# A change to a kernel

A Trainium2 kernel in Tile for eight cores. Each change is traced through the code before it is run; then its result is given, and at the end why.

## The inputs

From the reference program:

~~~python
D_MODEL = 1024
BATCH = 1
SEQ = 256
DEPTH = 1
HEAD_DIM = 64
MOBA_HEADS = 8
SB_HEADS = 8
MOBA_WIDTH = MOBA_HEADS * HEAD_DIM
SB_WIDTH = SB_HEADS * HEAD_DIM
MOBA_BLOCK = 256
MOBA_TOPK = 3
MOBA_Q_CHUNK = 16
SB_Q_BLOCK = 128
MEM_TOKENS = 256
X_HEADS = 4
X_HEAD_DIM = 128
X_WIDTH = X_HEADS * X_HEAD_DIM
D_FF = 4 * D_MODEL
IN_COLS = 3 * MOBA_WIDTH + 3 * SB_WIDTH + 2 * D_MODEL
RMS_EPS = 1e-6
NEG = -1e30
kernel_name = "hybrid_moba_stickbreak_gated_block"
_drawn_inputs = setup_float32
def setup_float32(seed: int = 0) -> dict:
    key = jax.random.key(0)
    ks = jax.random.split(key, 20)
    def w(k, shape, fan_in):
        return jax.random.normal(k, shape, jnp.float32) * (fan_in ** -0.5)
    def gain(k, shape):
        return 1.0 + 0.02 * jax.random.normal(k, shape, jnp.float32)
    L = DEPTH
    return {
        "x": jax.random.normal(ks[0], (BATCH, SEQ, D_MODEL), jnp.float32),
        "mem": jax.random.normal(ks[1], (BATCH, MEM_TOKENS, D_MODEL), jnp.float32),
        "g_mix": gain(ks[2], (L, D_MODEL)),
        "w_in": w(ks[3], (L, D_MODEL, IN_COLS), D_MODEL),
        "w_br_moba": w(ks[4], (L, MOBA_WIDTH, D_MODEL), MOBA_WIDTH),
        "w_br_sb": w(ks[5], (L, SB_WIDTH, D_MODEL), SB_WIDTH),
        "w_out": w(ks[6], (L, D_MODEL, D_MODEL), D_MODEL),
        "g_cross": gain(ks[7], (L, D_MODEL)),
        "g_mem": gain(ks[8], (L, D_MODEL)),
        "w_xq": w(ks[9], (L, D_MODEL, X_WIDTH), D_MODEL),
        "w_xkv": w(ks[10], (L, D_MODEL, 2 * X_WIDTH), D_MODEL),
        "w_xo": w(ks[11], (L, X_WIDTH, D_MODEL), X_WIDTH),
        "g_mlp": gain(ks[12], (L, D_MODEL)),
        "w_up": w(ks[13], (L, D_MODEL, D_FF), D_MODEL),
        "w_down": w(ks[14], (L, D_FF, D_MODEL), D_FF),
        "g_final": gain(ks[15], (D_MODEL,)),
    }
def setup_float32(seed=0):
    import zlib
    import numpy as np
    out = dict(_drawn_inputs(seed))
    spreads = {}
    factors = {'g_mix': 5.273, 'g_cross': 8.0, 'g_mem': 8.0, 'g_mlp': 9.989, 'g_final': 8.056}
    for name, (base, spread) in spreads.items():
        noise = np.random.default_rng([zlib.crc32(name.encode()), seed]).standard_normal(out[name].shape)
        drawn = base * np.exp(spread * noise) if base else spread * noise
        out[name] = __import__('jax').numpy.asarray(drawn.astype(out[name].dtype))
    for name, factor in factors.items():
        out[name] = (out[name] * factor).astype(out[name].dtype)
    return out
def setup_inputs():
    return {k: jnp.asarray(v).astype(jnp.bfloat16) for k, v in setup_float32(0).items()}
~~~

## The kernel

This version passes the check below.

~~~python
from concourse import mybir, bass
from concourse import masks
from concourse.libnrt import PhysicalAddress, get_dma_mask_from_physical, logical_to_physical_core_id
BF = mybir.dt.bfloat16
F16 = mybir.dt.float16
F32 = mybir.dt.float32
ACT = mybir.ActivationFunctionType
OP = mybir.AluOpType
AX = mybir.AxisListType
ALL8 = ("core_a", "core_b", "hbm")
GROUPS = [list(range(8))]
EPS = 1e-6
def input_shard_spec():
    return {
        "w_br_moba": (None, None, ALL8),
        "w_br_sb": (None, None, ALL8),
        "w_out": (None, ALL8, None),
        "w_xkv": (None, None, ALL8),
        "w_up": (None, None, ALL8),
        "w_down": (None, ALL8, None),
    }
def kernel(tc, ins, outs):
    nc = tc.nc
    out = outs[0]
    x_d, mem_d, w_in = ins["x"][0], ins["mem"][0], ins["w_in"][0]
    w_qkv = w_in[:, 0:3072].rearrange("(p k) (t j h c) -> p k t j h c", k=8, t=2, j=3, h=8)
    w_gate = w_in[:, 3072:5120].rearrange("(p k) (t s c) -> p k t s c", k=8, t=2, s=8)
    with tc.manual_schedule(), tc.sbuf_pool(name="sb", bufs=1) as sb, tc.psum_pool(name="ps", bufs=7) as psp, tc.psum_pool(name="pw", bufs=1) as pwp:
        def T(name, shape, dt):
            return sb.tile(shape, dt, name=name)
        def PS(name, shape, dt=F32):
            return psp.tile(shape, dt, name=name, tag="ps")
        e0 = T("e0", [128, 8, 256], F16)
        e1 = [T("e1a", [128, 8, 128], F16), T("e1b", [128, 8, 128], F16)]
        e2 = [T("e2a", [128, 8, 128], F16), T("e2b", [128, 8, 128], F16)]
        e4 = [T("e4a", [128, 8, 128], BF), T("e4b", [128, 8, 128], BF)]
        e5 = [T("e5a", [128, 8, 128], BF), T("e5b", [128, 8, 64], BF), T("e5c", [128, 8, 64], BF)]
        e6 = e0[:].bitcast(BF)
        shared = [t[:] for t in [e0] + e1 + e2 + e4 + e5]
        with tc.collective(replica_groups=GROUPS, shared_outs=shared, sems=14) as cc:
            sem = cc.sems
            def gather(i, dst, src):
                n = cc.remote_dma_broadcast_einops(dst[:], src, remote_sem=sem[i], repeat="R p f -> S p R f")
                cc.wait_inc(sem[i], n, acquire=[dst[:]])
            def alltoall(i, dst, src):
                n = cc.remote_dma_broadcast_einops(dst[:], src, remote_sem=sem[i], rearrange="R p S f -> S p R f")
                cc.wait_inc(sem[i], n, acquire=[dst[:]])
            def after(dma, inst):
                tc.add_manual_dep(dma.ins, inst.ins.name, mybir.DependencyInfo(mybir.DependencyClass.Sync, mybir.DependencyReason.DATA))
            x_t = T("x_t", [128, 2, 1024], BF)
            xv = x_d.rearrange("(t p) d -> p t d", p=128)
            pid_s = nc.sync.partition_id()
            nc.scalar.dma_start(out=x_t[:, 0], in_=xv[:, 0])
            nc.scalar.dma_start(out=x_t[:, 1], in_=xv[:, 1])
            gmix = T("gmix", [128, 8], BF)
            nc.scalar.dma_start(out=gmix[:], in_=ins["g_mix"][0].rearrange("(p k) -> p k", k=8))
            nc.scalar.preload_act_table_set("natural_log_exp_and_others")
            wqk = [None, None]
            for t in (1, 0):
                wqk[t] = T("wqk%d" % t, [128, 8, 2, 64], BF)
                for j in range(2):
                    nc.sync.dma_start(out=wqk[t][:, :, j], in_=w_qkv[:, :, t, j, bass.ds(pid_s, 1), :].rearrange("p k a c -> p k (a c)"))
            wv = T("wv", [128, 8, 2, 64], BF)
            for t in (1, 0):
                nc.sync.dma_start(out=wv[:, :, t], in_=w_qkv[:, :, t, 2, bass.ds(pid_s, 1), :].rearrange("p k a c -> p k (a c)"))
            wg = T("wg", [128, 8, 2, 128], BF)
            for t in range(2):
                nc.sync.dma_start(out=wg[:, :, t], in_=w_gate[:, :, t, bass.ds(pid_s, 1), :].rearrange("p k a c -> p k (a c)"))
            mem_t = T("mem_t", [128, 2, 1024], BF)
            nc.sync.dma_start(out=mem_t[:, 0], in_=mem_d[0:128, :])
            wbr = T("wbr", [128, 8, 128], BF)
            nc.sync.dma_start(out=wbr[0:64], in_=ins["w_br_moba"][0].rearrange("(s d) c -> d s c", d=64))
            nc.sync.dma_start(out=wbr[64:128], in_=ins["w_br_sb"][0].rearrange("(s d) c -> d s c", d=64))
            nc.sync.dma_start(out=mem_t[:, 1], in_=mem_d[128:256, :])
            gmem = T("gmem", [128, 8], BF)
            nc.sync.dma_start(out=gmem[:], in_=ins["g_mem"][0].rearrange("(p k) -> p k", k=8))
            glr = T("glr", [16, 128], BF)
            nc.sync.dma_start(out=glr[0:8], in_=ins["g_cross"][0].rearrange("(k p) -> k p", p=128))
            nc.sync.dma_start(out=glr[8:16], in_=ins["g_mlp"][0].rearrange("(k p) -> k p", p=128))
            nones = T("nones", [128, 128], BF)
            nc.vector.memset(nones[:], -1.0)
            wz = T("wz", [128, 512], BF)
            nc.vector.memset(wz[:], 0.0)
            idb = T("idb", [128, 128], BF)
            masks.make_identity(nc, idb[:])
            id2 = T("id2", [128, 2, 256], BF)
            nc.vector.memset(id2[:], 0.0)
            ones_f = T("ones_f", [128, 128], F32)
            nc.vector.memset(ones_f[:], 1.0)
            ones_m = T("ones_m", [128, 128], BF)
            nc.vector.memset(ones_m[:], 1.0 / 1024)
            ones_h = T("ones_h", [128, 128], F16)
            nc.vector.memset(ones_h[:], 1.0)
            ss3 = T("ss3", [128, 2], F32)
            nc.vector.memset(ss3[:], 0.0)
            epst = T("epst", [128, 1], F32)
            nc.vector.memset(epst[:], EPS)
            ngm = T("ngm", [128, 128], BF)
            nc.vector.memset(ngm[:], 0.0)
            slopes = T("slopes", [128, 8], F32)
            for h in range(8):
                nc.vector.memset(slopes[:, h:h + 1], 2.0 ** (-(h + 1)))
            nsuf = T("nsuf", [128, 128], BF)
            nc.gpsimd.affine_select(out=nsuf[:], in_=nones[:], pattern=[[-1, 128]], compare_op=OP.is_ge, fill=0.0, base=0, channel_multiplier=1)
            nc.gpsimd.affine_select(out=ngm[:], in_=ngm[:], pattern=[[1, 128]], compare_op=OP.is_gt, fill=-1e30, base=0, channel_multiplier=-1)
            ali = T("ali", [128, 384], F32)
            nc.gpsimd.iota(ali[:, 0:128], pattern=[[1, 128]], base=0, channel_multiplier=-1, allow_small_or_imprecise_dtypes=True)
            nc.gpsimd.iota(ali[:, 128:384], pattern=[[1, 256]], base=-128, channel_multiplier=-1, allow_small_or_imprecise_dtypes=True)
            nc.gpsimd.affine_select(out=ali[:, 0:128], in_=ali[:, 0:128], pattern=[[-1, 128]], compare_op=OP.is_ge, fill=-1e32, base=0, channel_multiplier=1)
            nc.gpsimd.affine_select(out=ali[:, 128:384], in_=ali[:, 128:384], pattern=[[-1, 256]], compare_op=OP.is_ge, fill=-1e32, base=128, channel_multiplier=1)
            pid_p = nc.gpsimd.partition_id()
            gmem_f = T("gmem_f", [128, 8], F32)
            slope = T("slope", [128, 1], F32)
            nc.gpsimd.tensor_copy(slope[:], slopes[:, bass.ds(pid_p, 1)])
            ali_b = T("ali_b", [128, 384], BF)
            nc.gpsimd.tensor_scalar(ali_b[:], ali[:], slope[:], None, op0=OP.mult)
            sel = T("sel", [128, 2, 32], BF)
            nc.gpsimd.tensor_copy(id2[:, 0, 0:128], idb[:])
            nc.gpsimd.tensor_copy(id2[:, 1, 128:256], idb[:])
            nc.gpsimd.tensor_copy(sel[:], id2[:, :, bass.ds(pid_p * 32, 32)])
            warm = pwp.tile([128, 512], F32, name="warm", tag="pw")
            def keep_warm(n):
                for _ in range(n):
                    nc.tensor.matmul(warm[:], nones[:], wz[:], start=True, stop=True)
            keep_warm(5)
            idf = T("idf", [128, 128], F32)
            nc.vector.tensor_copy(idf[:], idb[:])
            idh = T("idh", [128, 128], F16)
            nc.vector.tensor_copy(idh[:], idb[:])
            gmix_f = T("gmix_f", [128, 8], F32)
            junk = T("junk", [128, 1024], F32)
            xss = T("xss", [128, 2], F32)
            rstd = T("rstd", [128, 2], F32)
            junk2 = T("junk2", [128, 1024], BF)
            nc.vector.scalar_tensor_tensor(junk2[:], x_t[:, 0], 1.0 / 1024, x_t[:, 0], OP.mult, OP.mult, accum_out=xss[:, 0:1])
            nc.vector.tensor_copy(gmix_f[:], gmix[:])
            nc.scalar.activation(junk[:], x_t[:, 1], ACT.Square, scale=1.0 / 32, accum_out=xss[:, 1:2])
            xg = T("xg", [128, 8, 256], F16)
            pts = [PS("pt", [128, 2, 256], BF) for _ in range(4)]
            for t in range(2):
                for k in range(8):
                    nc.tensor.transpose(pts[k // 2][:, k % 2, t * 128:t * 128 + 128], x_t[:, t, k::8], idb[:])
            diag = T("diag", [128, 2, 128], F32)
            def evac_x(k):
                if k >= 6:
                    nc.scalar.activation(xg[:, k], pts[k // 2][:, k % 2], ACT.Copy, scale=gmix_f[:, k:k + 1])
                else:
                    nc.vector.tensor_scalar(xg[:, k], pts[k // 2][:, k % 2], gmix_f[:, k:k + 1], None, op0=OP.mult)
            nc.scalar.activation(rstd[:], xss[:], ACT.Ln, bias=epst[:])
            nc.scalar.activation(rstd[:], rstd[:], ACT.Exp, scale=-0.5)
            for k in (0, 1, 2, 3, 6, 7):
                evac_x(k)
            for t in range(2):
                nc.vector.tensor_scalar(diag[:, t], idf[:], rstd[:, t:t + 1], None, op0=OP.mult)
            for k in (4, 5):
                evac_x(k)
            keep_warm(1)
            zps = PS("zps", [128, 384])
            nc.tensor.matmul(zps[:, 0:128], idb[:], ngm[:], start=True, stop=True)
            nc.tensor.matmul(zps[:, 256:384], idb[:], ngm[:], start=False, stop=True, skip_group_check=True)
            rps = PS("rps", [128, 256])
            qkp = {}
            def qk_mm(t, ks, first):
                for k in ks:
                    nc.tensor.matmul(qkp[t][:], wqk[t][:, k].rearrange("p j c -> p (j c)"), xg[:, k], start=(first and k == ks[0]), stop=(k == 5))
            qkp[1] = PS("qkp", [128, 256])
            qk_mm(1, (0, 1, 2), True)
            for t in range(2):
                nc.tensor.matmul(rps[:, t * 128:t * 128 + 128], ones_f[:], diag[:, t], start=True, stop=True)
            qk_mm(1, (3, 6, 7, 4, 5), False)
            rbc = T("rbc", [128, 256], F32)
            nc.scalar.copy(rbc[:], rps[:])
            qTs = [T("qTa", [128, 256], F32), T("qTb", [128, 256], F16)]
            kTs = [T("kTa", [128, 256], F32), T("kTb", [128, 256], F16)]
            for t in (1, 0):
                if t == 0:
                    qkp[t] = PS("qkp", [128, 256])
                    qk_mm(0, (0, 1, 2, 3, 6, 7, 4, 5), True)
                r0 = 64 * t
                nc.vector.scalar_tensor_tensor(qTs[t][r0:r0 + 64], qkp[t][0:64], 0.125, rbc[0:64], OP.mult, OP.mult)
                nc.vector.tensor_tensor(kTs[t][r0:r0 + 64], qkp[t][64:128], rbc[64:128], op=OP.mult)
            sps = [PS("sps", [128, 128]), PS("sps", [128, 256])]
            nc.tensor.matmul(sps[1][:], idb[:], ali_b[:, 128:384], start=True, stop=True)
            nc.tensor.matmul(sps[0][:], idb[:], ali_b[:, 0:128], start=True, stop=True)
            nc.tensor.matmul(zps[:, 0:256], kTs[1][64:128, 0:128], qTs[1][64:128, :], start=False, stop=True, skip_group_check=True)
            nc.tensor.matmul(zps[:, 256:384], kTs[1][64:128, 128:256], qTs[1][64:128, 128:256], start=False, stop=True, skip_group_check=True)
            vps = [PS("vps", [128, 128]) for _ in range(2)]
            def v_mm(t):
                for k in range(8):
                    nc.tensor.matmul(vps[t][:], xg[:, k, t * 128:t * 128 + 128], wv[:, k].rearrange("p t c -> p (t c)"), start=(k == 0), stop=(k == 7))
            v_mm(0)
            nc.tensor.matmul(sps[1][:], qTs[0][0:64, 128:256], kTs[0][0:64, :], start=False, stop=True, skip_group_check=True)
            nc.tensor.matmul(sps[0][:], qTs[0][0:64, 0:128], kTs[0][0:64, 0:128], start=False, stop=True, skip_group_check=True)
            az = T("az", [128, 384], F32)
            l_t = T("l_t", [128, 384], F16)
            r_hi = T("r_hi", [128, 384], BF)
            r_lo = T("r_lo", [128, 384], BF)
            nmx = T("nmx", [128, 2], F32)
            prc = T("prc", [128, 2], F32)
            psum_ = T("psum_", [128, 2], F32)
            p_t = T("p_t", [128, 384], F16)
            a_t = T("a_t", [128, 384], F16)
            v_t = T("v_t", [128, 2, 128], F16)
            tsl = (slice(0, 128), slice(128, 384))
            def suffix(lh, lo, rh):
                nc.tensor.matmul(zps[:, 0:384], lh[:], rh[:], start=False, stop=True, skip_group_check=True)
                nc.tensor.matmul(zps[:, 128:256], lo[:], rh[:, 256:384], start=False, stop=True, skip_group_check=True)
            def gate_mm(t, ks):
                for k in ks:
                    nc.tensor.matmul(gps[t][:], wg[:, k, t], xg[:, k], start=(k == 0), stop=(k == 7))
            r_f = T("r_f", [128, 384], F32)
            nc.scalar.activation(az[:], zps[:], ACT.Abs)
            nc.vector.tensor_scalar(r_f[:], zps[:], 0.0, None, op0=OP.max)
            nc.scalar.activation(az[:], az[:], ACT.Exp, scale=-1.0)
            nc.scalar.activation(l_t[:], az[:], ACT.Ln, bias=1.0)
            nc.vector.tensor_copy(r_hi[:], r_f[:])
            for t in (1, 0):
                nc.vector.tensor_reduce(nmx[:, t:t + 1], sps[t][:], axis=AX.X, op=OP.max, negate=True)
            nc.vector.tensor_tensor(r_lo[:], r_f[:], r_hi[:], op=OP.subtract)
            gps = [PS("gps", [128, 256]), PS("gps", [128, 256])]
            v_mm(1)
            suffix(nsuf, nones, r_hi)
            suffix(nsuf, nones, l_t)
            suffix(nsuf, nones, r_lo)
            nc.scalar.activation(v_t[:, 0], vps[0][:], ACT.Copy, scale=rstd[:, 0:1])
            for t in (1, 0):
                nc.scalar.activation(p_t[:, tsl[t]], sps[t][:], ACT.Exp, bias=nmx[:, t:t + 1], accum_out=psum_[:, t:t + 1])
                nc.vector.reciprocal(prc[:, t:t + 1], psum_[:, t:t + 1])
                nc.vector.tensor_scalar(p_t[:, tsl[t]], p_t[:, tsl[t]], prc[:, t:t + 1], None, op0=OP.mult)
            nc.scalar.activation(v_t[:, 1], vps[1][:], ACT.Copy, scale=rstd[:, 1:2])
            nc.scalar.activation(a_t[:], zps[:], ACT.Exp)
            nc.scalar.preload_act_table_set("sigmoid_and_others")
            ptp = [PS("ptp", [128, 128], F16), PS("ptp", [128, 256], F16)]
            pT = T("pT", [128, 384], F16)
            for i in range(2):
                nc.tensor.transpose(ptp[1][:, 128 * i:128 * i + 128], p_t[:, 128 + 128 * i:256 + 128 * i], idh[:])
            nc.vector.tensor_copy(pT[:, 128:384], ptp[1][:])
            gate_mm(0, range(0, 4))
            nc.tensor.transpose(ptp[0][:], p_t[:, 0:128], idh[:])
            nc.vector.tensor_copy(pT[:, 0:128], ptp[0][:])
            gate_mm(0, range(4, 6))
            gt = T("gt", [128, 2, 256], F32)
            def gate_act(t):
                nc.vector.tensor_tensor(gt[:, t], gps[t][:], rbc[:], op=OP.mult)
                nc.scalar.activation(gt[:, t], gt[:, t], ACT.Sigmoid)
            ops = [PS("ops", [128, 128]) for _ in range(2)]
            o_t = [T("o_ta", [128, 128], F16), T("o_tb", [128, 128], F16)]
            for h in range(2):
                for r0, src in ((64, a_t), (0, pT)):
                    nc.tensor.matmul(ops[h][r0:r0 + 64, :], v_t[:, 0, r0:r0 + 64], src[:, 128 * h:128 * h + 128], start=True, stop=(h == 0), tile_position=(0, r0))
                    if h == 1:
                        nc.tensor.matmul(ops[h][r0:r0 + 64, :], v_t[:, 1, r0:r0 + 64], src[:, 256:384], start=False, stop=True, tile_position=(0, r0))
                i_o = nc.vector.tensor_copy(o_t[h][:], ops[h][:])
                gather(1 + h, e1[h], o_t[h][:])
            nc.gpsimd.tensor_copy(gmem_f[:], gmem[:])
            wo = T("wo", [128, 1024], BF)
            after(nc.sync.dma_start(out=wo[:], in_=ins["w_out"][0]), i_o)
            wxkv = T("wxkv", [128, 8, 128], BF)
            nc.sync.dma_start(out=wxkv[:], in_=ins["w_xkv"][0].rearrange("(p k) c -> p k c", k=8))
            wxq = T("wxq", [128, 8, 512], BF)
            wxq_d = ins["w_xq"][0].rearrange("(k p) c -> p k c", p=128)
            for i in range(3):
                nc.sync.dma_start(out=wxq[:, 2 * i:2 * i + 2], in_=wxq_d[:, 2 * i:2 * i + 2])
            mss = T("mss", [128, 2], F32)
            mrs = T("mrs", [128, 2], F32)
            mg = T("mg", [128, 8, 256], F16)
            mps = [None] * 4
            gate_mm(0, range(6, 8))
            nc.scalar.activation(junk[:], mem_t[:, 0], ACT.Square, accum_out=mss[:, 0:1])
            gate_act(0)
            gate_mm(1, range(8))
            def mem_tr(t):
                for i in (2 * t, 2 * t + 1):
                    mps[i] = PS("mps", [128, 2, 256], BF)
                    for k in range(2):
                        for u in range(2):
                            nc.tensor.transpose(mps[i][:, k, u * 128:u * 128 + 128], mem_t[:, u, 2 * i + k::8], idb[:])
            def evac_mem(k, eng):
                if eng is nc.vector:
                    nc.vector.tensor_scalar(mg[:, k], mps[k // 2][:, k % 2], gmem_f[:, k:k + 1], None, op0=OP.mult)
                else:
                    nc.scalar.activation(mg[:, k], mps[k // 2][:, k % 2], ACT.Copy, scale=gmem_f[:, k:k + 1])
            mem_tr(0)
            gate_act(1)
            nc.scalar.activation(junk[:], mem_t[:, 1], ACT.Square, accum_out=mss[:, 1:2])
            nc.scalar.preload_act_table_set("natural_log_exp_and_others")
            nc.scalar.activation(mrs[:], mss[:], ACT.Ln, scale=1.0 / 1024, bias=epst[:])
            nc.scalar.activation(mrs[:], mrs[:], ACT.Exp, scale=-0.5)
            for k in (0, 1):
                evac_mem(k, nc.vector)
            m0 = T("m0", [128, 256], F16)
            m1 = T("m1", [128, 256], F16)
            m_t = T("m_t", [128, 256], F16)
            for h in range(2):
                yps = [PS("yps", [128, 128]) for t in range(2)]
                for s in range(8):
                    for t in range(2):
                        nc.tensor.matmul(yps[t][:], wbr[64 * t:64 * t + 64, s], e1[h][64 * t:64 * t + 64, s], start=(s == 0), stop=(s == 7), tile_position=(64 * t, 0))
                ts = slice(128 * h, 128 * h + 128)
                nc.vector.tensor_tensor(m0[:, ts], yps[0][:], gt[:, 0, ts], op=OP.mult)
                nc.vector.tensor_tensor(m1[:, ts], yps[1][:], gt[:, 1, ts], op=OP.mult)
                nc.vector.tensor_tensor(m_t[:, ts], m0[:, ts], m1[:, ts], op=OP.add)
            mem_tr(1)
            for k in (2, 3):
                evac_mem(k, nc.vector)
            glp = PS("glp", [128, 16], BF)
            nc.tensor.transpose(glp[:], glr[:], idb[0:16, 0:16])
            gl = T("gl", [128, 16], BF)
            nc.vector.tensor_copy(gl[:], glp[:])
            xp = [T("xpa", [128, 8, 4, 32], F16), T("xpb", [128, 8, 4, 32], F16)]
            for h in range(2):
                for c in range(2):
                    wp_ = PS("wp_", [128, 2, 256])
                    for i in range(2):
                        cb = 4 * h + 2 * c + i
                        nc.tensor.matmul(wp_[:, i], wo[:, 128 * cb:128 * cb + 128], m_t[:], start=True, stop=True)
                    dst = xp[h][:, :, 2 * c:2 * c + 2, :].rearrange("p s c t -> p c s t")
                    src = wp_[:].rearrange("p c (s t) -> p c s t", s=8)
                    if c == 0:
                        nc.vector.tensor_copy(dst, src)
                    else:
                        i_xp = nc.scalar.copy(dst, src)
                alltoall(3 + h, e2[h], xp[h][:].rearrange("p s c t -> p s (c t)"))
                if h == 0:
                    for u in range(2):
                        nc.vector.tensor_scalar(diag[:, u], idf[:], mrs[:, u:u + 1], None, op0=OP.mult)
            for k in (4, 5):
                evac_mem(k, nc.vector)
            kvps = PS("kvps", [128, 256])
            def kv_mm(ks):
                for k in ks:
                    nc.tensor.matmul(kvps[:], wxkv[:, k], mg[:, k], start=(k == 0), stop=(k == 7))
            kv_mm(range(0, 4))
            mrp = PS("mrp", [128, 256])
            for t in range(2):
                nc.tensor.matmul(mrp[:, t * 128:t * 128 + 128], ones_f[:], diag[:, t], start=True, stop=True)
            mrbc = T("mrbc", [128, 256], F32)
            for k in (6, 7):
                evac_mem(k, nc.scalar)
            nc.scalar.copy(mrbc[:], mrp[:])
            for i in range(3, 4):
                d = nc.sync.dma_start(out=wxq[:, 2 * i:2 * i + 2], in_=wxq_d[:, 2 * i:2 * i + 2])
                if i == 3:
                    after(d, i_xp)
            xt = [PS("xta", [128, 4, 32]), PS("xtb", [128, 4, 32])]
            x1g = T("x1g", [128, 8, 32], F16)
            sq = T("sq", [128, 8, 32], BF)
            for h in range(2):
                for c in range(4):
                    cb = 4 * h + c
                    for u in range(2):
                        nc.tensor.matmul(xt[h][:, c], x_t[:, u, 128 * cb:128 * cb + 128], sel[:, u], start=(c == 0 and u == 0), stop=True, skip_group_check=True)
            kv_mm(range(4, 8))
            kv_t = T("kv_t", [128, 256], F16)
            def x1_half(h):
                for r in range(8):
                    nc.tensor.matmul(xt[h][:].rearrange("p c t -> p (c t)"), idh[:], e2[h][:, r], start=False, stop=True, skip_group_check=True)
                hs = slice(4 * h, 4 * h + 4)
                if h == 1:
                    nc.scalar.activation(sq[:, hs], xt[h][:], ACT.Square)
                nc.vector.tensor_tensor(x1g[:, hs], xt[h][:], gl[:, hs].unsqueeze(2).to_broadcast([128, 4, 32]), op=OP.mult)
                if h == 0:
                    nc.scalar.activation(sq[:, hs], xt[h][:], ACT.Square)
            i_kv = nc.vector.tensor_tensor(kv_t[:], kvps[:], mrbc[:], op=OP.mult)
            gather(0, e0, kv_t[:])
            x1_half(0)
            x1_half(1)
            gsum = T("gsum", [128, 128], F32)
            nc.gpsimd.tensor_copy(gsum[:, 0:32], idf[:, 0:32])
            for g in range(1, 4):
                nc.gpsimd.tensor_tensor(gsum[:, 0:32], gsum[:, 0:32], idf[:, 32 * g:32 * g + 32], op=OP.add)
            nc.gpsimd.tensor_scalar(gsum[:, 0:32], gsum[:, 0:32], 1.0 / 1024, None, op0=OP.mult)
            for g in range(1, 4):
                nc.gpsimd.tensor_copy(gsum[:, 32 * g:32 * g + 32], gsum[:, 0:32])
            wxo = T("wxo", [128, 4, 1024], BF)
            wxo_d = ins["w_xo"][0].rearrange("(k p) c -> p k c", p=128)
            for i in range(4):
                d = nc.sync.dma_start(out=wxo[:, :, 256 * i:256 * i + 256], in_=wxo_d[:, :, 256 * i:256 * i + 256])
                if i == 0:
                    after(d, i_kv)
            wup = T("wup", [128, 8, 512], BF)
            wup_d = ins["w_up"][0].rearrange("(k p) c -> p k c", p=128)
            for i in range(2):
                nc.sync.dma_start(out=wup[:, 2 * i:2 * i + 2], in_=wup_d[:, 2 * i:2 * i + 2])
            q2p = PS("q2p", [128, 4, 32])
            def q2_mm(ks):
                for k in ks:
                    for h in range(4):
                        nc.tensor.matmul(q2p[:, h], wxq[:, k, 128 * h:128 * h + 128], x1g[:, k], start=(k == 0 and h == 0), stop=(k == 7), skip_group_check=True)
            q2_mm(range(0, 4))
            ssp = PS("ssp", [128, 32])
            for k in range(8):
                nc.tensor.matmul(ssp[:], ones_m[:], sq[:, k], start=(k == 0), stop=(k == 7))
            q2_mm(range(4, 8))
            r1 = T("r1", [128, 32], F32)
            q2T = T("q2T", [128, 4, 32], F16)
            nc.scalar.activation(r1[:], ssp[:], ACT.Ln, bias=epst[:])
            nc.scalar.activation(r1[:], r1[:], ACT.Exp, scale=-0.5)
            nc.vector.scalar_tensor_tensor(q2T[:], q2p[:], 128 ** -0.5, r1[:].unsqueeze(1).to_broadcast([128, 4, 32]), OP.mult, OP.mult)
            s2p = PS("s2p", [128, 256])
            for h in range(4):
                nc.tensor.matmul(s2p[32 * h:32 * h + 32, :], q2T[:, h], e0[:, h], start=True, stop=True, tile_position=(0, 32 * h))
            vx = T("vx", [128, 4, 2, 128], F16)
            vtp = [PS("vtp", [128, 2, 2, 128], F16) for _ in range(2)]
            for h in range(4):
                for m in range(2):
                    nc.tensor.transpose(vtp[h // 2][:, h % 2, m], e0[:, 4 + h, 128 * m:128 * m + 128], idh[:])
            nm2 = T("nm2", [128, 1], F32)
            nc.vector.tensor_reduce(nm2[:], s2p[:], axis=AX.X, op=OP.max, negate=True)
            nc.vector.tensor_copy(vx[:, 0:2], vtp[0][:])
            p2 = T("p2", [128, 256], F16)
            l2 = T("l2", [128, 1], F32)
            nc.scalar.activation(p2[:], s2p[:], ACT.Exp, bias=nm2[:], accum_out=l2[:])
            nc.scalar.copy(vx[:, 2:4], vtp[1][:])
            nc.vector.reciprocal(l2[:], l2[:])
            p2tp = PS("p2tp", [128, 2, 128], F16)
            for m in range(2):
                nc.tensor.transpose(p2tp[:, m], p2[:, 128 * m:128 * m + 128], idh[:])
            dl = T("dl", [128, 128], F16)
            nc.vector.tensor_scalar(dl[:], idh[:], l2[:], None, op0=OP.mult)
            lbp = PS("lbp", [128, 128])
            nc.tensor.matmul(lbp[:], ones_h[:], dl[:], start=True, stop=True)
            p2T = T("p2T", [128, 2, 128], F16)
            nc.vector.tensor_copy(p2T[:], p2tp[:])
            o2p = PS("o2p", [128, 4, 32])
            for h in range(4):
                for m in range(2):
                    nc.tensor.matmul(o2p[:, h], vx[:, h, m], p2T[:, m, 32 * h:32 * h + 32], start=(m == 0), stop=(m == 1))
            lb = T("lb", [128, 4, 32], F32)
            nc.scalar.copy(lb[:], lbp[:].rearrange("p (h t) -> p h t", h=4))
            o2T = T("o2T", [128, 4, 32], F16)
            nc.vector.tensor_tensor(o2T[:], o2p[:], lb[:], op=OP.mult)
            keep_warm(2)
            h3 = [T("h3a", [128, 4, 32], BF), T("h3b", [128, 4, 32], BF)]
            x2h = T("x2h", [128, 8, 32], F16)
            for j in range(2):
                for c in range(4):
                    cb = 4 * j + c
                    for h in range(4):
                        nc.tensor.matmul(xt[j][:, c], wxo[:, h, 128 * cb:128 * cb + 128], o2T[:, h], start=False, stop=True, skip_group_check=True)
                js = slice(4 * j, 4 * j + 4)
                gs = slice(8 + 4 * j, 12 + 4 * j)
                i_h3 = nc.vector.tensor_tensor(h3[j][:], xt[j][:], gl[:, gs].unsqueeze(2).to_broadcast([128, 4, 32]), op=OP.mult)
                i_x2 = nc.scalar.copy(x2h[:, js], xt[j][:])
                gather(5 + j, e4[j], h3[j][:].rearrange("p c t -> p (c t)"))
            for i in range(2, 4):
                d = nc.sync.dma_start(out=wup[:, 2 * i:2 * i + 2], in_=wup_d[:, 2 * i:2 * i + 2])
                if i == 2:
                    after(d, i_h3)
            wdn = T("wdn", [128, 4, 1024], BF)
            wdn_d = ins["w_down"][0].rearrange("(k p) c -> p k c", p=128)
            for i in range(4):
                fs, cs = slice(2 * (i % 2), 2 * (i % 2) + 2), slice(512 * (i // 2), 512 * (i // 2) + 512)
                nc.sync.dma_start(out=wdn[:, fs, cs], in_=wdn_d[:, fs, cs])
            gfin = T("gfin", [128, 256], BF)
            for g in range(4):
                nc.sync.dma_start(out=gfin[32 * g:32 * g + 32], in_=ins["g_final"][256 * g:256 * g + 256].partition_broadcast(32))
            keep_warm(2)
            x2r = PS("x2r", [128, 2, 128])
            for j in range(2):
                for g in range(4):
                    nc.tensor.matmul(x2r[32 * g:32 * g + 32, j], x2h[:, 2 * g + j], idh[:], start=True, stop=True, skip_group_check=True, tile_position=(0, 32 * g))
            ss2 = T("ss2", [128, 1], F32)
            nc.scalar.activation(junk[:, 0:256], x2r[:].rearrange("p j c -> p (j c)"), ACT.Square, accum_out=ss2[:])
            x2f = T("x2f", [128, 256], F32)
            nc.scalar.copy(x2f[:], x2r[:].rearrange("p j c -> p (j c)"))
            ups = [PS("ups", [128, 256]) for _ in range(4)]
            u2 = T("u2", [128, 4, 256], BF)
            u_r = T("u_r", [128, 4, 256], BF)
            for j in range(2):
                e4v = e4[j][:].rearrange("p r (c t) -> p c r t", c=4)
                for f, c in [(f, c) for cs in ((0, 1), (2, 3)) for f in range(4) for c in cs] if j else [(f, c) for f in range(4) for c in range(4)]:
                        nc.tensor.matmul(ups[f][:], wup[:, 4 * j + c, 128 * f:128 * f + 128], e4v[:, c], start=(j == 0 and c == 0), stop=(j == 1 and c == 3))
                if j == 0:
                    g2p = PS("g2p", [128, 1])
                    nc.tensor.matmul(g2p[:], gsum[:], ss2[:], start=True, stop=True)
                    r2 = T("r2", [128, 1], F32)
                    nc.vector.tensor_scalar(r2[:], g2p[:], EPS, None, op0=OP.add)
                    nc.vector.reciprocal(r2[:], r2[:])
            for f in range(4):
                nc.scalar.activation(u_r[:, f], ups[f][:], ACT.Relu)
                nc.vector.tensor_tensor(u2[:, f], u_r[:, f], u_r[:, f], op=OP.mult)
            pieces = [[(0, 0), (1, 0), (0, 1), (1, 1)], [(2, 0), (3, 0)], [(2, 1), (3, 1)]]
            p5 = [T("p5a", [128, 8, 128], BF), T("p5b", [128, 8, 64], BF), T("p5c", [128, 8, 64], BF)]
            for n, blocks in enumerate(pieces):
                dps = {gj: PS("dps", [128, 256]) for gj in blocks}
                for fs in (((0,), (1,), (2,), (3,)) if n == 0 else ((0, 1), (2, 3)) if n == 1 else ((0, 1, 2, 3),)):
                    for g, j in blocks:
                        cb = 2 * g + j
                        for f in fs:
                            nc.tensor.matmul(dps[g, j][:], wdn[:, f, 128 * cb:128 * cb + 128], u2[:, f], start=(f == 0), stop=(f == 3))
                for i, gj in enumerate(blocks):
                    dst = p5[n][:, :, 32 * i:32 * i + 32]
                    src = dps[gj][:].rearrange("p (s t) -> p s t", s=8)
                    if i % 2 == (n > 0):
                        nc.scalar.copy(dst, src)
                    else:
                        nc.vector.tensor_copy(dst, src)
                alltoall(7 + n, e5[n], p5[n][:])
            x3 = T("x3", [128, 256], F32)
            x3g = T("x3g", [128, 256], F32)
            g3p = PS("g3p", [128, 1])
            for n, blocks in enumerate(pieces):
                x3p = PS("x3p", [128, 256])
                for r in range(8):
                    for i, (g, j) in enumerate(blocks):
                        nc.tensor.matmul(x3p[32 * g:32 * g + 32, 128 * j:128 * j + 128], e5[n][:, r, 32 * i:32 * i + 32], idb[:], start=(r == 0 and j == blocks[0][1]), stop=(r == 7), tile_position=(0, 32 * g), skip_group_check=True)
                jc = slice(128 * blocks[0][1], 128 * blocks[-1][1] + 128)
                pr = slice(32 * blocks[0][0], 32 * blocks[-1][0] + 32)
                nc.vector.scalar_tensor_tensor(x3[pr, jc], x3p[pr, jc], r2[pr], x2f[pr, jc], OP.mult, OP.add)
                nc.scalar.activation(junk[pr, jc], x3[pr, jc], ACT.Square, accum_out=ss3[pr, n // 2:n // 2 + 1])
                nc.vector.tensor_tensor(x3g[pr, jc], x3[pr, jc], gfin[pr, jc], op=OP.mult)
            for j in range(2):
                nc.tensor.matmul(g3p[:], gsum[:], ss3[:, j:j + 1], start=(j == 0), stop=(j == 1))
            r3 = T("r3", [128, 1], F32)
            nc.scalar.activation(r3[:], g3p[:], ACT.Ln, bias=epst[:])
            nc.scalar.activation(r3[:], r3[:], ACT.Exp, scale=-0.5)
            fin = T("fin", [128, 256], BF)
            nc.vector.tensor_scalar(fin[:, 0:128], x3g[:, 0:128], r3[:], None, op0=OP.mult)
            nc.scalar.activation(fin[:, 128:256], x3g[:, 128:256], ACT.Copy, scale=r3[:])
            for arm in tc.SwitchCoreId([mybir.EngineType.Pool]):
                rank = arm.logical % 8
                masks_ = []
                for r in range(8):
                    src = logical_to_physical_core_id(arm.logical - rank + r, arm.node_id_4)
                    dst = logical_to_physical_core_id(arm.logical - rank, arm.node_id_4)
                    masks_.append(get_dma_mask_from_physical(src, dst))
                to = PhysicalAddress.from_phys(dst, node_id=arm.node_id_4)
                n_in = sum(bin(m).count("1") for m in masks_)
                for h in range(4):
                    hp = slice(32 * h, 32 * h + 32)
                    cc.remote_dma(e6[hp, rank], fin[hp], remote_sem=sem[10 + h], pid=to.pnc, routing_id=to.rid, dma_engine_mask=masks_[rank])
                if rank == 0:
                    for h in range(4):
                        cc.wait_inc(sem[10 + h], n_in, acquire=[e0[32 * h:32 * h + 32]])
            ov = out[0].rearrange("(r t) (g j) -> g t r j", t=32, g=4)
            for g in range(4):
                nc.sync.dma_start(out=ov[g], in_=e6[32 * g:32 * g + 32])
~~~

## The check

Each version is built for the chip and then run in the instruction-level simulator with its race detector on. The run must end, and the outputs must be finite and agree with the reference within bounds. A version can fail by a data race, a semaphore race, a deadlock, NaN or inf, wrong values, a read of memory that it has not written, or a refusal by the build. The simulator fills memory that was never written with NaN and refuses most reads of bytes that still belong to an earlier tile. Tile gives a tile its slot at its first write; tiles of one tag take their slots in the order in which the code first writes them, while other ready work may be reordered; a deadlock over slots is found when the kernel is built. The race detector takes semaphore waits and drains, with what follows from them, as order. Queue order serves between TensorE's matmuls and transposes, except in the row-tile case below; on another engine it does not order a compute instruction's write after an earlier compute instruction's read, whatever the distance. It also counts as data races, when nothing orders them, two engines on one PSUM bank and 32-partition quadrant, reads included; two matmuls from different row tiles of one tiling mode into one bank and quadrant; and two Pool instructions in which different Q7 cores both read or both write the same 16 partitions, the cores being counted from each operand's start partition. A wait on an engine's compute instruction covers its earlier compute instructions. Most reads of SBUF or PSUM bytes last written under another tensor's name are refused, padding included.

## Change 1, to the kernel above

~~~diff
--- before.py
+++ after.py
@@ -34,9 +34,9 @@
         e1 = [T("e1a", [128, 8, 128], F16), T("e1b", [128, 8, 128], F16)]
         e2 = [T("e2a", [128, 8, 128], F16), T("e2b", [128, 8, 128], F16)]
         e4 = [T("e4a", [128, 8, 128], BF), T("e4b", [128, 8, 128], BF)]
-        e5 = [T("e5a", [128, 8, 128], BF), T("e5b", [128, 8, 64], BF), T("e5c", [128, 8, 64], BF)]
-        e6 = e0[:].bitcast(BF)
-        shared = [t[:] for t in [e0] + e1 + e2 + e4 + e5]
+        e5 = [T("e5a", [128, 8, 128], BF), T("e5b", [128, 8, 96], BF), T("e5c", [128, 8, 32], BF)]
+        e6 = [T("e6" + "abcd"[g], [32, 8, 256], BF) for g in range(4)]
+        shared = [t[:] for t in [e0] + e1 + e2 + e4 + e5 + e6]
         with tc.collective(replica_groups=GROUPS, shared_outs=shared, sems=14) as cc:
             sem = cc.sems
             def gather(i, dst, src):
@@ -91,7 +91,7 @@
             nc.vector.memset(ones_m[:], 1.0 / 1024)
             ones_h = T("ones_h", [128, 128], F16)
             nc.vector.memset(ones_h[:], 1.0)
-            ss3 = T("ss3", [128, 2], F32)
+            ss3 = T("ss3", [32, 3], F32)
             nc.vector.memset(ss3[:], 0.0)
             epst = T("epst", [128, 1], F32)
             nc.vector.memset(epst[:], EPS)
@@ -365,13 +365,6 @@
             gather(0, e0, kv_t[:])
             x1_half(0)
             x1_half(1)
-            gsum = T("gsum", [128, 128], F32)
-            nc.gpsimd.tensor_copy(gsum[:, 0:32], idf[:, 0:32])
-            for g in range(1, 4):
-                nc.gpsimd.tensor_tensor(gsum[:, 0:32], gsum[:, 0:32], idf[:, 32 * g:32 * g + 32], op=OP.add)
-            nc.gpsimd.tensor_scalar(gsum[:, 0:32], gsum[:, 0:32], 1.0 / 1024, None, op0=OP.mult)
-            for g in range(1, 4):
-                nc.gpsimd.tensor_copy(gsum[:, 32 * g:32 * g + 32], gsum[:, 0:32])
             wxo = T("wxo", [128, 4, 1024], BF)
             wxo_d = ins["w_xo"][0].rearrange("(k p) c -> p k c", p=128)
             for i in range(4):
@@ -452,18 +445,18 @@
             for i in range(4):
                 fs, cs = slice(2 * (i % 2), 2 * (i % 2) + 2), slice(512 * (i // 2), 512 * (i // 2) + 512)
                 nc.sync.dma_start(out=wdn[:, fs, cs], in_=wdn_d[:, fs, cs])
-            gfin = T("gfin", [128, 256], BF)
-            for g in range(4):
-                nc.sync.dma_start(out=gfin[32 * g:32 * g + 32], in_=ins["g_final"][256 * g:256 * g + 256].partition_broadcast(32))
+            gfin = T("gfin", [32, 1024], BF)
+            nc.sync.dma_start(out=gfin[:], in_=ins["g_final"][0:1024].partition_broadcast(32))
             keep_warm(2)
-            x2r = PS("x2r", [128, 2, 128])
+            x2f = T("x2f", [32, 2, 512], F32)
+            ss2 = T("ss2", [32, 2], F32)
             for j in range(2):
-                for g in range(4):
-                    nc.tensor.matmul(x2r[32 * g:32 * g + 32, j], x2h[:, 2 * g + j], idh[:], start=True, stop=True, skip_group_check=True, tile_position=(0, 32 * g))
-            ss2 = T("ss2", [128, 1], F32)
-            nc.scalar.activation(junk[:, 0:256], x2r[:].rearrange("p j c -> p (j c)"), ACT.Square, accum_out=ss2[:])
-            x2f = T("x2f", [128, 256], F32)
-            nc.scalar.copy(x2f[:], x2r[:].rearrange("p j c -> p (j c)"))
+                x2r = PS("x2r", [32, 4, 128])
+                for c in range(4):
+                    nc.tensor.matmul(x2r[:, c], x2h[:, 4 * j + c], idh[:], start=(c == 0), stop=True, skip_group_check=True)
+                x2v = x2r[:].rearrange("p c t -> p (c t)")
+                nc.scalar.activation(junk[0:32, 0:512], x2v, ACT.Square, scale=1.0 / 32, accum_out=ss2[:, j:j + 1])
+                nc.scalar.copy(x2f[:, j], x2v)
             ups = [PS("ups", [128, 256]) for _ in range(4)]
             u2 = T("u2", [128, 4, 256], BF)
             u_r = T("u_r", [128, 4, 256], BF)
@@ -472,52 +465,60 @@
                 for f, c in [(f, c) for cs in ((0, 1), (2, 3)) for f in range(4) for c in cs] if j else [(f, c) for f in range(4) for c in range(4)]:
                         nc.tensor.matmul(ups[f][:], wup[:, 4 * j + c, 128 * f:128 * f + 128], e4v[:, c], start=(j == 0 and c == 0), stop=(j == 1 and c == 3))
                 if j == 0:
-                    g2p = PS("g2p", [128, 1])
-                    nc.tensor.matmul(g2p[:], gsum[:], ss2[:], start=True, stop=True)
-                    r2 = T("r2", [128, 1], F32)
-                    nc.vector.tensor_scalar(r2[:], g2p[:], EPS, None, op0=OP.add)
+                    r2 = T("r2", [32, 1], F32)
+                    nc.vector.tensor_scalar(r2[:], ss2[:, 0:1], ss2[:, 1:2], EPS, op0=OP.add, op1=OP.add)
                     nc.vector.reciprocal(r2[:], r2[:])
             for f in range(4):
                 nc.scalar.activation(u_r[:, f], ups[f][:], ACT.Relu)
                 nc.vector.tensor_tensor(u2[:, f], u_r[:, f], u_r[:, f], op=OP.mult)
-            pieces = [[(0, 0), (1, 0), (0, 1), (1, 1)], [(2, 0), (3, 0)], [(2, 1), (3, 1)]]
-            p5 = [T("p5a", [128, 8, 128], BF), T("p5b", [128, 8, 64], BF), T("p5c", [128, 8, 64], BF)]
-            for n, blocks in enumerate(pieces):
-                dps = {gj: PS("dps", [128, 256]) for gj in blocks}
-                for fs in (((0,), (1,), (2,), (3,)) if n == 0 else ((0, 1), (2, 3)) if n == 1 else ((0, 1, 2, 3),)):
-                    for g, j in blocks:
-                        cb = 2 * g + j
+            pieces = [(0, 1, 2, 3), (4, 5, 6), (7,)]
+            forder = [((0,), (1,), (2,), (3,)), ((0, 1), (2, 3)), ((0, 1, 2, 3),)]
+            p5 = [T("p5" + "abc"[n], [128, 8, 32 * len(cbs)], BF) for n, cbs in enumerate(pieces)]
+            for n, cbs in enumerate(pieces):
+                dps = {cb: PS("dps", [128, 256]) for cb in cbs}
+                for fs in forder[n]:
+                    for cb in cbs:
                         for f in fs:
-                            nc.tensor.matmul(dps[g, j][:], wdn[:, f, 128 * cb:128 * cb + 128], u2[:, f], start=(f == 0), stop=(f == 3))
-                for i, gj in enumerate(blocks):
+                            nc.tensor.matmul(dps[cb][:], wdn[:, f, 128 * cb:128 * cb + 128], u2[:, f], start=(f == 0), stop=(f == 3))
+                for i, cb in enumerate(cbs):
                     dst = p5[n][:, :, 32 * i:32 * i + 32]
-                    src = dps[gj][:].rearrange("p (s t) -> p s t", s=8)
-                    if i % 2 == (n > 0):
+                    src = dps[cb][:].rearrange("p (s t) -> p s t", s=8)
+                    if cb % 2:
+                        nc.vector.tensor_copy(dst, src)
+                    else:
                         nc.scalar.copy(dst, src)
-                    else:
-                        nc.vector.tensor_copy(dst, src)
                 alltoall(7 + n, e5[n], p5[n][:])
-            x3 = T("x3", [128, 256], F32)
-            x3g = T("x3g", [128, 256], F32)
-            g3p = PS("g3p", [128, 1])
-            for n, blocks in enumerate(pieces):
-                x3p = PS("x3p", [128, 256])
+            x3 = T("x3", [32, 1024], F32)
+            x3g = T("x3g", [32, 1024], F32)
+            x2v = x2f[:].rearrange("p j c -> p (j c)")
+            ms3 = T("ms3", [32, 1], F32)
+            r3 = T("r3", [32, 1], F32)
+            for n, cbs in enumerate(pieces):
+                w = 128 * len(cbs)
+                cs = slice(128 * cbs[0], 128 * cbs[0] + w)
+                x3p = PS("x3p", [32, w])
                 for r in range(8):
-                    for i, (g, j) in enumerate(blocks):
-                        nc.tensor.matmul(x3p[32 * g:32 * g + 32, 128 * j:128 * j + 128], e5[n][:, r, 32 * i:32 * i + 32], idb[:], start=(r == 0 and j == blocks[0][1]), stop=(r == 7), tile_position=(0, 32 * g), skip_group_check=True)
-                jc = slice(128 * blocks[0][1], 128 * blocks[-1][1] + 128)
-                pr = slice(32 * blocks[0][0], 32 * blocks[-1][0] + 32)
-                nc.vector.scalar_tensor_tensor(x3[pr, jc], x3p[pr, jc], r2[pr], x2f[pr, jc], OP.mult, OP.add)
-                nc.scalar.activation(junk[pr, jc], x3[pr, jc], ACT.Square, accum_out=ss3[pr, n // 2:n // 2 + 1])
-                nc.vector.tensor_tensor(x3g[pr, jc], x3[pr, jc], gfin[pr, jc], op=OP.mult)
-            for j in range(2):
-                nc.tensor.matmul(g3p[:], gsum[:], ss3[:, j:j + 1], start=(j == 0), stop=(j == 1))
-            r3 = T("r3", [128, 1], F32)
-            nc.scalar.activation(r3[:], g3p[:], ACT.Ln, bias=epst[:])
+                    for i in range(len(cbs)):
+                        nc.tensor.matmul(x3p[:, 128 * i:128 * i + 128], e5[n][:, r, 32 * i:32 * i + 32], idb[:], start=(r == 0 and i == 0), stop=(r == 7), skip_group_check=True)
+                nc.vector.scalar_tensor_tensor(x3[:, cs], x3p[:], r2[:], x2v[:, cs], OP.mult, OP.add)
+                if n < 2:
+                    nc.scalar.activation(junk[0:32, cs], x3[:, cs], ACT.Square, scale=1.0 / 32, accum_out=ss3[:, n:n + 1])
+                else:
+                    nc.vector.scalar_tensor_tensor(junk[0:32, cs], x3[:, cs], 1.0 / 1024, x3[:, cs], OP.mult, OP.mult, accum_out=ss3[:, n:n + 1])
+                    nc.vector.tensor_scalar(ms3[:], ss3[:, 0:1], ss3[:, 1:2], EPS, op0=OP.add, op1=OP.add)
+                if n < 2:
+                    nc.gpsimd.tensor_tensor(x3g[:, cs], x3[:, cs], gfin[:, cs], op=OP.mult)
+                else:
+                    nc.vector.tensor_tensor(x3g[:, cs], x3[:, cs], gfin[:, cs], op=OP.mult)
+            nc.scalar.activation(r3[:], ss3[:, 2:3], ACT.Ln, bias=ms3[:])
             nc.scalar.activation(r3[:], r3[:], ACT.Exp, scale=-0.5)
-            fin = T("fin", [128, 256], BF)
-            nc.vector.tensor_scalar(fin[:, 0:128], x3g[:, 0:128], r3[:], None, op0=OP.mult)
-            nc.scalar.activation(fin[:, 128:256], x3g[:, 128:256], ACT.Copy, scale=r3[:])
+            fin = T("fin", [32, 1024], BF)
+            for g in range(4):
+                cs = slice(256 * g, 256 * g + 256)
+                if g % 2:
+                    nc.scalar.activation(fin[:, cs], x3g[:, cs], ACT.Copy, scale=r3[:])
+                else:
+                    nc.vector.tensor_scalar(fin[:, cs], x3g[:, cs], r3[:], None, op0=OP.mult)
             for arm in tc.SwitchCoreId([mybir.EngineType.Pool]):
                 rank = arm.logical % 8
                 masks_ = []
@@ -527,12 +528,12 @@
                     masks_.append(get_dma_mask_from_physical(src, dst))
                 to = PhysicalAddress.from_phys(dst, node_id=arm.node_id_4)
                 n_in = sum(bin(m).count("1") for m in masks_)
-                for h in range(4):
-                    hp = slice(32 * h, 32 * h + 32)
-                    cc.remote_dma(e6[hp, rank], fin[hp], remote_sem=sem[10 + h], pid=to.pnc, routing_id=to.rid, dma_engine_mask=masks_[rank])
+                for g in range(4):
+                    cs = slice(256 * g, 256 * g + 256)
+                    cc.remote_dma(e6[g][:, rank], fin[:, cs], remote_sem=sem[10 + g], pid=to.pnc, routing_id=to.rid, dma_engine_mask=masks_[rank])
                 if rank == 0:
-                    for h in range(4):
-                        cc.wait_inc(sem[10 + h], n_in, acquire=[e0[32 * h:32 * h + 32]])
+                    for g in range(4):
+                        cc.wait_inc(sem[10 + g], n_in, acquire=[e6[g][:]])
             ov = out[0].rearrange("(r t) (g j) -> g t r j", t=32, g=4)
             for g in range(4):
-                nc.sync.dma_start(out=ov[g], in_=e6[32 * g:32 * g + 32])
+                nc.sync.dma_start(out=ov[g], in_=e6[g][:])
~~~

### Trace

1. The diff, in order.
 - `e5b`/`e5c` become 96 and 32 wide; `e6` changes from `e0[:].bitcast(BF)` to four tiles `e6a`..`e6d` of [32, 8, 256] BF, added to `shared`.
 - `ss3` becomes [32, 3].
 - `gsum` and its Pool instructions go.
 - `gfin` becomes [32, 1024], filled by one DMA.
 - `x2r` becomes two PSUM tiles [32, 4, 128]; `x2f` is [32, 2, 512], `ss2` is [32, 2].
 - `g2p` goes; `r2` is computed on VectorE.
 - `pieces` become column blocks 4, 3, 1; `p5`, `dps` and the evacuation engines follow.
 - `x3`, `x3g` become [32, 1024]; `g3p` goes, `ms3` appears, Pool takes two multiplies, `fin` is [32, 1024].
 - The last sends use `e6[g][:, rank]` and `fin[:, cs]`; the rank 0 wait acquires `e6[g][:]`; the output DMA reads `e6[g][:]`.

2. Space. `e6` adds 4 x 4096 = 16384 bytes per partition. The widened row tiles (`x2f`, `x3`, `x3g`, `gfin`, `fin`) add about 12 KiB. The tiles together come to roughly 170 KB, against about 208 KiB usable, so the total is not close to the limit.

3. `x2r`. For j=0, c=0..3, `x2h[:, 4 * j + c]` is a [128, 32] stationary operand and `idh[:]` is [128, 128], both F16. The output is [32, 128] at columns 128c, and 4 x 128 x 4 = 2048 bytes is exactly one bank. Does the single `start=(c == 0)` spoil c=1..3? The Trainium skill's PSUM page says that the first flag clears the bits over the whole bank in the written quadrant, and that a later write onto clear bits overwrites. Columns 1..3 are therefore overwritten correctly. j=1 uses another tile. ScalarE alone reads each one.

4. `ss2` and `r2`. `Square` with `scale=1.0 / 32` gives sums divided by 1024 in columns 0 and 1. `tensor_scalar(r2[:], ss2[:, 0:1], ss2[:, 1:2], EPS, ...)` has an F32 [32, 1] pointer scalar and an immediate, all from partition 0. The reciprocal is the squared rstd, which is what relu squared needs. `gsum` had no readers besides `g2p` and `g3p`, both removed.

5. PSUM slots, seven under tag `ps`. The order is x2r, x2r, four `ups`, then four, three and one `dps`, then three `x3p`. The two `x2r` and four `ups` need six slots. The `xt` pair is released by the `h3` multiplies and the `x2h` copies, all written earlier. `dps` waits for the Relu reads or for the copies of earlier blocks, which depend on no later tile. Is there a cycle? Each `x3p` needs its e5 arrival, and the three alltoalls stand before all the `x3p` in the code; no slot held by an `x3p` blocks a `dps`. No cycle appears.

6. The exchanges. Piece 0 is [128, 8, 128], piece 1 [128, 8, 96], piece 2 [128, 8, 32], each matching its `e5`. Copies fill 32i..32i+32 for every i. Semaphores 7, 8 and 9 serve them, 10 to 13 the last sends, so 14 suffice.

7. `x3p`. Widths are 512, 384 and 128 F32, at most one bank. For n=0, r=0, i=0 starts and i=1..3 overwrite onto cleared bits; r=1..7 accumulate; for n=1, i=0..2; for n=2 only i=0. All use quadrant 0 and K=128, so there are no separate row tiles. `scalar_tensor_tensor` has one PSUM tensor input, and `x2v` was rebound to `x2f` before it is used. Column 128·cb matches 512j + 128c with cb = 4j+c.

8. The norm tail. ScalarE writes `ss3` columns 0 and 1; VectorE writes column 2. `ms3` is columns 0 plus 1 plus EPS, written after n=1's Square in program order and read as `bias=ms3[:]`. Each square sum carries 1/1024. The sum is right, and its cross-engine reads are tracked by Tile. `junk` columns 896:1024 on VectorE do not overlap the tail's ScalarE columns 0:896; older writes there are tracked tiles too.

9. The Pool multiplies. `nc.gpsimd.tensor_tensor(x3g[:, cs], x3[:, cs], gfin[:, cs])` has SBUF operands only, all starting at partition 0. Columns 0:512 and 512:896 do not overlap, and the same Q7 cores serve the same partitions. `fin` for g=3 reads columns 768:1024, part from Pool and part from VectorE, through dependencies Tile makes.

10. The last sends. Each core sends four [32, 256] blocks. Their destination is fixed by `dst = logical_to_physical_core_id(arm.logical - rank, ...)`, which is rank 0. On rank 0 the eight senders fill `e6[g][:, 0..7]`, and `cc.wait_inc(sem[10 + g], n_in, acquire=[e6[g][:]])` covers them. The mask counts are as before, since the block shape is unchanged. The output map `g t r j` fits [32, 8, 256].

11. Who writes `e6a`..`e6d` on ranks 1 to 7? Every remote DMA goes to rank 0, and no memset or local copy names these tiles. Yet `nc.sync.dma_start(out=ov[g], in_=e6[g][:])` stands outside `if rank == 0:` and outside the arm loop, so every core executes it. On core 5, for example, all 4096 bytes of each of the 32 partitions are read and nobody ever wrote them.

12. Did the earlier form have this hole? There `e6` was `e0[:].bitcast(BF)`, and `gather(0, e0, kv_t[:])` filled all of `e0` on every core. Ranks 1 to 7 then stored stale but written, finite KV bytes. The change removes precisely that writer. Could listing the tiles in `shared` initialise them? The printed lines show only that they are passed as `shared_outs`; no fill is visible. The code of `tc.collective` itself is not printed.

13. Weighing. Arithmetic, slots, semaphores and PSUM use close on the lines traced. The remaining fault is the output DMA on the seven cores that receive no final block: it reads never-written bytes on every schedule, which the simulator holds as NaN. The comparison evidently rests on rank 0's output, since the others stored KV bytes before, so a pass remains possible if a plain copy of unwritten bytes on those cores goes unnoticed. The forecast is a read of unwritten memory, with NaN in those cores' output as its other possible face.

Verdict before the run: it reads memory that it has not written, or goes out of bounds (chance of passing: 36 in 100).

### Result

The version read memory that it had not written, or went out of bounds.

~~~text
concourse.bass_interp.WorkerFailure: Worker process crashed during simulation: 2 (exit code 1), 4 (exit code 1), 5 (exit code 1), 6 (exit code 1), 8 (exit code 1)
Worker 2 raised RuntimeError: Attempt to read data for sbuf tensor e6a_115 (id: 16) accessed memory that's uninitialized
(The other workers' errors are in this exception's `raised`, and on stderr.)
~~~

## Trying a fix

Step 11 found this fault. The `e6a` of worker 2's message is `e6[0]`, the first tile that the closing loop's DMA reads. Step 12 names the lost writer. Aiming `e6` again at `e0`, filled by `gather` on every core, supplies written bytes for all four blocks.

~~~diff
--- before.py
+++ after.py
@@ -36,6 +36,6 @@
         e4 = [T("e4a", [128, 8, 128], BF), T("e4b", [128, 8, 128], BF)]
         e5 = [T("e5a", [128, 8, 128], BF), T("e5b", [128, 8, 96], BF), T("e5c", [128, 8, 32], BF)]
-        e6 = [T("e6" + "abcd"[g], [32, 8, 256], BF) for g in range(4)]
-        shared = [t[:] for t in [e0] + e1 + e2 + e4 + e5 + e6]
+        e6 = e0[:].bitcast(BF)
+        shared = [t[:] for t in [e0] + e1 + e2 + e4 + e5]
         with tc.collective(replica_groups=GROUPS, shared_outs=shared, sems=14) as cc:
             sem = cc.sems
@@ -531,9 +531,9 @@
                 for g in range(4):
                     cs = slice(256 * g, 256 * g + 256)
-                    cc.remote_dma(e6[g][:, rank], fin[:, cs], remote_sem=sem[10 + g], pid=to.pnc, routing_id=to.rid, dma_engine_mask=masks_[rank])
+                    cc.remote_dma(e6[32 * g:32 * g + 32, rank], fin[:, cs], remote_sem=sem[10 + g], pid=to.pnc, routing_id=to.rid, dma_engine_mask=masks_[rank])
                 if rank == 0:
                     for g in range(4):
-                        cc.wait_inc(sem[10 + g], n_in, acquire=[e6[g][:]])
+                        cc.wait_inc(sem[10 + g], n_in, acquire=[e0[32 * g:32 * g + 32]])
             ov = out[0].rearrange("(r t) (g j) -> g t r j", t=32, g=4)
             for g in range(4):
-                nc.sync.dma_start(out=ov[g], in_=e6[g][:])
+                nc.sync.dma_start(out=ov[g], in_=e6[32 * g:32 * g + 32])
~~~

Every core's output DMA now reads `e0`, written by the KV gather. Rank 0's reads of `e0` precede its `e4` and `e5` sends, on which every final block depends, so the reuse stays ordered. The row layout of `fin` is kept. The new risk is a send from partitions 0 to 31 into another quadrant for g above 0; a fault hidden in the new norm tail is also possible. Both seem less likely than a pass. Chance of passing: 86 in 100.

The patched version passed the check.

The pass confirms that written bytes under the final stores satisfy the check; the patched version was not run on a chip. The patch only quiets the check: rank 0's output is as before, and ranks 1 to 7 still store meaningless bytes, now old KV bytes. It gives up the separate `e6` tiles and keeps the row layout. A VectorE memset of those tiles before the first gather would be another place to mend, untried.

## Why change 1 failed

The rule follows from the check's text, which lists a read of memory that the version has not written: the SBUF bytes that a `dma_start` reads must be written on the core that runs it. `wait_inc` cannot help, because it declares a gain and fills nothing. A store after the join waits for the largest count over the arms, and then reads whatever its own core holds. Before the change, `gather(0, e0, kv_t[:])` protected these stores on every core.

On a chip likely only the checker objects: rank 0 receives all its blocks, and the other cores store meaningless bytes in either version. Not run.

The trace in hindsight. The forecast before the first run was right. Step 11 decided it, with step 10's fixed destination and step 12's account of the earlier `e0` view. Step 10 gives a wrong reason for the unchanged mask counts: `get_dma_mask_from_physical(src, dst)` takes the two cores and no block shape. Step 5 names too few sources of slots for `dps`: the two `x2r` and four `ups` leave a seventh slot, and the `x2r` slots come free after ScalarE's reads, so the first `dps` need not take its slot from a `ups`. Its finding of no cycle holds. Recounts agree: 16384 bytes for the four `e6` tiles, 12 KiB of net growth in the row tiles, and semaphores 0 to 13 making 14.

Step 12 left open whether `shared_outs` initialises the tiles, since the code of `tc.collective` is not printed; the result settles that it does not. Step 13's "The comparison evidently rests on rank 0's output" fits the pass of the patched version, in which the other cores store old KV bytes, but no run tests it alone. Its doubt that the copy might go unnoticed is settled: the read itself is refused. Why workers 1, 3 and 7 are missing from the list is not printed.

To carry over. When a receive buffer stops being a view of an older buffer and becomes its own tile, list who writes it on each core, and compare that with every core that runs the later read, especially a read placed outside the rank's branch.
